# A change to a kernel

A Trainium2 kernel in raw Bass. Each change is traced through the code before it is run; then its result is given, and at the end why.

## The inputs

From the reference program:

~~~python
D_MODEL = 1024
BATCH = 1
SEQ = 1024
DEPTH = 1
DEC_BATCH = 8
DEC_SEQ = 4
PAST_LEN = 2048
PAGE_SIZE = 128
D_MIX = D_MODEL
D_RNN = D_MIX // 2
D_ATTN = D_MIX - D_RNN
N_RNN_BLOCKS = 8
RNN_BLOCK = D_RNN // N_RNN_BLOCKS
CONV_WIDTH = 4
LRU_C = 8.0
N_HEADS = 8
HEAD_DIM = D_ATTN // N_HEADS
DILATED_PATTERNS = ((128, 1), (512, 4), (2048, 16))
CLASS_BLOCK = 128
MAX_WINDOW = max(w for w, _ in DILATED_PATTERNS)
D_IN = 2 * D_RNN + 3 * D_ATTN
N_KEYS = 128
N_EXPERTS = N_KEYS * N_KEYS
PEER_HEADS = 8
PEER_QDIM = 256
PEER_HALF = PEER_QDIM // 2
PEER_TOPK = 16
PEER_TOKEN_BLOCK = 256
EPS = 1e-6
kernel_name = 'hymba_rglru_dilated_peer_step'
_drawn_inputs = setup_inputs
def setup_inputs(seed: int = 0) -> dict:
    key = jax.random.key(seed)
    ks = jax.random.split(key, 24)
    f32 = jnp.float32
    def nrm(k, shape, scale):
        return jax.random.normal(k, shape, f32) * scale
    win_buf = min(MAX_WINDOW, PAST_LEN)
    a0 = jax.random.uniform(ks[10], (DEPTH, D_RNN), f32, 0.9, 0.999)
    return {
        'x_prompt': nrm(ks[0], (BATCH, SEQ, D_MODEL), 1.0),
        'x_sample': nrm(ks[1], (DEC_BATCH, DEC_SEQ, D_MODEL), 1.0),
        'cache_k': nrm(ks[2], (DEPTH, DEC_BATCH, win_buf, N_HEADS, HEAD_DIM), 1.0),
        'cache_v': nrm(ks[3], (DEPTH, DEC_BATCH, win_buf, N_HEADS, HEAD_DIM), 1.0),
        'state_conv': nrm(ks[4], (DEPTH, DEC_BATCH, CONV_WIDTH - 1, D_RNN), 1.0),
        'state_h': nrm(ks[5], (DEPTH, DEC_BATCH, D_RNN), 0.5),
        'g_mix': 1.0 + nrm(ks[6], (DEPTH, D_MODEL), 0.05),
        'w_in': nrm(ks[7], (DEPTH, D_MODEL, D_IN), D_MODEL ** -0.5),
        'conv_w': nrm(ks[8], (DEPTH, CONV_WIDTH, D_RNN), CONV_WIDTH ** -0.5),
        'conv_b': nrm(ks[9], (DEPTH, D_RNN), 0.02),
        'w_a': nrm(ks[11], (DEPTH, N_RNN_BLOCKS, RNN_BLOCK, RNN_BLOCK), RNN_BLOCK ** -0.5),
        'b_a': nrm(ks[12], (DEPTH, D_RNN), 0.02),
        'w_x': nrm(ks[13], (DEPTH, N_RNN_BLOCKS, RNN_BLOCK, RNN_BLOCK), RNN_BLOCK ** -0.5),
        'b_x': nrm(ks[14], (DEPTH, D_RNN), 0.02),
        'lru_lambda': jnp.log(a0) - jnp.log1p(-a0),
        'g_rnn_out': 1.0 + nrm(ks[15], (DEPTH, D_RNN), 0.05),
        'g_attn_out': 1.0 + nrm(ks[16], (DEPTH, D_ATTN), 0.05),
        'w_out': nrm(ks[17], (DEPTH, D_MIX, D_MODEL), D_MIX ** -0.5),
        'g_ffn': 1.0 + nrm(ks[18], (DEPTH, D_MODEL), 0.05),
        'w_query': nrm(ks[19], (DEPTH, D_MODEL, PEER_HEADS * PEER_QDIM), D_MODEL ** -0.5),
        'sub_keys': nrm(ks[20], (DEPTH, PEER_HEADS, 2, N_KEYS, PEER_HALF), PEER_HALF ** -0.5),
        'expert_u': nrm(ks[21], (DEPTH, N_EXPERTS, D_MODEL), D_MODEL ** -0.5),
        'expert_v': nrm(ks[22], (DEPTH, N_EXPERTS, D_MODEL), PEER_HEADS ** -0.5),
        'g_final': 1.0 + nrm(ks[23], (D_MODEL,), 0.05),
    }
def setup_inputs(seed=0):
    import zlib
    import numpy as np
    out = dict(_drawn_inputs(seed))
    spreads = {}
    factors = {'b_a': 6.64, 'b_x': 6.214}
    for name, (base, spread) in spreads.items():
        noise = np.random.default_rng([zlib.crc32(name.encode()), seed]).standard_normal(out[name].shape)
        drawn = base * np.exp(spread * noise) if base else spread * noise
        out[name] = __import__('jax').numpy.asarray(drawn.astype(out[name].dtype))
    for name, factor in factors.items():
        out[name] = (out[name] * factor).astype(out[name].dtype)
    return out
~~~

## The kernel

This version passes the check below. Parts that the changes do not touch are left out, as marked.

~~~python
import math
from contextlib import ExitStack
from collections import namedtuple
from itertools import accumulate
import concourse.bass as bass
from concourse import mybir
F32, BF16, I32, U32 = mybir.dt.float32, mybir.dt.bfloat16, mybir.dt.int32, mybir.dt.uint32
ALU, ACT, AX = mybir.AluOpType, mybir.ActivationFunctionType, mybir.AxisListType
EPS = 1e-6
P = 128
HALF = 512
D = 1024
KC = D // P
DR = 512
CC = DR // P
SEQ, DB, DT = 1024, 8, 4
NS = DB * DT
NTOK = SEQ + NS
PT = SEQ // P
# ... lines 20 to 26 left out
R_CONVW, R_CONVB, R_BA, R_BX, R_LAM, R_GRNN, R_GATT, R_GMIX, R_GFFN, R_SCONV = 0, 4, 5, 6, 7, 8, 9, 10, 12, 14
R_SH = R_SCONV + DB * (CW - 1)
N_ROWS = R_SH + DB
class Shop:
    def __init__(self, nc, ctx, stage, last=True):
        self.nc, self.ctx, self.stage, self.sems, self.last = nc, ctx, stage, [], last
# ... lines 33 to 35 left out
        for n, (held, sem) in enumerate(self.sems):
# ... lines 37 to 39 left out
        for held, sem in self.sems:
# ... lines 41 to 45 left out
    def sem(self, name):
        held = self.nc.semaphore(f"{self.stage}_{name}")
        self.sems.append((held, held.__enter__()))
        return self.sems[-1][1]
def cols(tile, rows=P):
    return bass.ds(tile * P, rows)
class Constants:
    def __init__(self, nc, a, c, far, s, take, turned):
# ... lines 54 to 56 left out
        self.rows_landed, self.blocks_landed, self.gates_stored = (
            s.sem(x) for x in ("rows_landed", "blocks_landed", "gates_stored"))
# ... lines 59 to 65 stand in the diff
                (R_GMIX, a["g_mix"][0].rearrange("(r e) -> r e", e=DR)),
                (R_GFFN, a["g_ffn"][0].rearrange("(r e) -> r e", e=DR)),
# ... lines 68 to 73 stand in the diff
            for half in range(2):
                sp.dma_start(blocks[64 * half:64 * half + 64, g, :, 64 * half:64 * half + 64],
                             a[w][0].rearrange("(t two) i o -> two i t o", two=2)[half]).then_inc(self.blocks_landed, 16)
# ... lines 77 to 106 left out
    def act(self, act):
        act.wait_ge(self.params_ready, 1)
        act.wait_ge(self.step, 1)
        self.nc.scalar.activation(self.c.w2[:], self.c.w1[:], ACT.Exp, scale=-1.0).then_inc(self.exp_done, 1)
    def dve(self, dve):
        nc, c, n = self.nc, self.c, [0]
        def then(ins):
            n[0] += 1
            ins.then_inc(self.step, 1)
            dve.wait_ge(self.step, n[0])
        dve.wait_ge(self.turned_ready, 1)
        nc.vector.tensor_copy(c.par[:, :, 0:N_ROWS], self.turned[:, :, 0:N_ROWS]).then_inc(self.params_ready, 1)
        dve.wait_ge(self.params_ready, 1)
        lam = c.par[:, :, R_LAM]
        then(nc.vector.scalar_tensor_tensor(out=c.w1[:], in0=lam, scalar=-1.0, in1=lam, op0=ALU.mult, op1=ALU.max))
        for g, r in ((c.g_mix, R_GMIX), (c.g_ffn, R_GFFN)):
            then(nc.vector.tensor_copy(g[:].rearrange("p (r t) -> p r t", t=CC),
                                       c.par[:, :, r:r + 2].rearrange("p t r -> p r t")))
# ... lines 125 to 127 left out
    def take(self, name, shape, dt=F32):
        count = math.prod(shape[1:])
        words = count // 2 if dt is BF16 else count
        view = self.whole[0:shape[0], self.used:self.used + words]
        self.used += words
        assert self.used <= self.whole.shape[1], (name, self.used)
        if dt is not F32:
            view = view.bitcast(dt)
        if len(shape) == 3:
            view = view.rearrange("p (a n) -> p a n", a=shape[1])
        if len(shape) == 4:
            view = view.rearrange("p (a b n) -> p a b n", a=shape[1], b=shape[2])
        return view
Stage = namedtuple("Stage", "pool sp pe act dve")
class Doorway:
# ... lines 143 to 147 left out
    def leave(self, eng):
        eng.sem_inc(self.left, 1)
# ... lines 150 to 152 left out
    def act(self, eng, m):
        pass
    def dve(self, eng, m):
        pass
    def sp(self, eng, m):
        pass
# ... lines 159 to 161 left out
    def __init__(self, tok, first, last, cost, lead=0):
        self.tok, self.first, self.last = tok, first + lead, last
# ... lines 164 to 170 left out
    def act(self, eng, m):
        self.tok.act_to(eng, self.upto(m))
    def dve(self, eng, m):
        self.tok.dve_to(eng, self.upto(m))
    def sp(self, eng, m):
        self.tok.sp_to(eng, self.upto(m))
# ... lines 177 to 180 left out
        self.router, self.last = router, last
# ... lines 182 to 186 left out
    def act(self, eng, m):
        self.router.act_to(eng, self.upto(m))
    def dve(self, eng, m):
        if m < 0:
            self.router.dve_begin(eng)
        self.router.dve_to(eng, self.upto(m))
    def sp(self, eng, m):
        pass
    def pool(self, eng):
        self.router.pool_begin(eng)
class Ring:
    def __init__(self, s, banks):
        self.banks, self.size = banks, len(banks)
        self.made = s.sem("made")
        self.free = [s.sem(f"free{i}") for i in range(self.size)]
    def bank(self, n):
        return self.banks[n % self.size]
    def freed(self, n):
        return self.free[n % self.size]
    def room(self, eng, n):
        if n >= self.size:
            eng.wait_ge(self.freed(n), n // self.size)
    def filled(self, eng, n):
        eng.wait_ge(self.made, n + 1)
    def emptied(self, eng, n):
        eng.wait_ge(self.freed(n), n // self.size + 1)
# ... lines 213 to 218 left out
class Masks:
    def __init__(self, nc, c, far, s, take_held, take):
        self.nc, self.c, self.far = nc, c, far
        self.mult, self.bias = take_held("mult", [P, SEQ]), take_held("bias", [P, SEQ])
        self.s_mult, self.s_bias = take("s_mult", [NS, c.SK]), take("s_bias", [NS, c.SK])
        self.n_mult, self.n_bias = take("n_mult", [NS, DB, NS]), take("n_bias", [NS, DB, NS])
# ... lines 225 to 230 stand in the diff
        nc, c, dist = self.nc, self.c, self.dist
        nc.gpsimd.iota(self.jrow[:, 0:1], pattern=[[0, 1]], base=0, channel_multiplier=1).then_inc(self.iota_ready, 1)
        nc.gpsimd.iota(dist[:, 0:SEQ], pattern=[[-1, SEQ]], base=SEQ - P, channel_multiplier=1).then_inc(self.iota_ready, 1)
        pool.wait_ge(self.mask_done, 1)
        nc.gpsimd.iota(dist[0:NS, 0:HALF], pattern=[[-1, 4], [-4, P]], base=HALF,
                       channel_multiplier=0).then_inc(self.iota_ready, 1)
        nc.gpsimd.iota(dist[0:NS, HALF:c.SK], pattern=[[-1, 4], [-16, c.OLD]], base=PAST,
                       channel_multiplier=0).then_inc(self.iota_ready, 1)
# ... lines 239 to 246 stand in the diff
            ins.then_inc(self.step, 1)
            dve.wait_ge(self.step, n[0])
        def multiplicity(rows, width, out):
            di, bi, df, tm = (x[0:rows, 0:width] for x in (dist, bits, near, even))
            then(nc.vector.tensor_copy(df, di))
            then(nc.vector.tensor_scalar(out, df, 128.0, None, ALU.is_le))
            for dil, win in ((4, 512.0), (16, 2048.0)):
                then(nc.vector.tensor_single_scalar(bi, di, dil - 1, ALU.bitwise_and))
                then(nc.vector.tensor_copy(tm, bi))
                then(nc.vector.tensor_single_scalar(tm, tm, 0.0, ALU.is_equal))
                then(nc.vector.scalar_tensor_tensor(out=tm, in0=df, scalar=win, in1=tm, op0=ALU.is_le, op1=ALU.mult))
                then(nc.vector.tensor_tensor(out, out, tm, ALU.add))
# ... lines 259 to 268 stand in the diff
        for k, (width, out) in enumerate(((c.SK, self.s_mult), (DB * NS, new_mult))):
            dve.wait_ge(self.iota_ready, 4 + k)
            df = near[0:NS, 0:width]
            then(nc.vector.tensor_copy(df, dist[0:NS, 0:width]))
            then(nc.vector.tensor_scalar(df, df, self.jf[:, 0:1], None, ALU.add))
            then(nc.vector.tensor_copy(dist[0:NS, 0:width], df))
            multiplicity(NS, width, out)
            if k == 0:
                dve.sem_inc(self.mask_done, 1)
        then(nc.vector.tensor_scalar(even[0:NS, 0:DB * NS], df, self.jf[:, 0:1], None, ALU.is_le))
        then(nc.vector.tensor_tensor(new_mult, new_mult, even[0:NS, 0:DB * NS], ALU.mult))
        bias_of(self.s_bias, self.s_mult)
        bias_of(new_bias, new_mult)
        dve.sem_inc(self.kept, 1)
    def sp(self, sp):
        sp.wait_ge(self.mask_done, 1)
        for x, whole in enumerate((self.mult, self.bias)):
            sp.dma_start(self.far.mask[x], whole).then_inc(self.stored, 16)
        sp.wait_ge(self.kept, 1)
        for x, (some, new) in enumerate(((self.s_mult, self.n_mult), (self.s_bias, self.n_bias))):
            for b in range(DB):
                rows = slice(NS * (b % 4), NS * (b % 4) + NS)
                sp.dma_start(self.far.s_mask[x, b // 4, rows, 0:self.c.SK], some).then_inc(self.stored, 16)
                sp.dma_start(self.far.s_mask[x, b // 4, rows, self.c.SK:], new[:, b, :]).then_inc(self.stored, 16)
    def sp_end(self, sp):
        sp.wait_ge(self.stored, 16 * (2 + 4 * DB))
def project(nc, a, c, far, ctx, door, stage, tiles, take, banks, pace_of, first_things=None, masks=None, weights=None, here=None):
    NT = len(tiles)
    sample = tiles[-1] == PT
    first = tiles[0] == 0
    TP = (NT - 1) * P if sample else NT * P
    T = TP + (NS if sample else 0)
    base = tiles[0] * P
    size = lambda k: NS if tiles[k] == PT else P
# ... lines 303 to 306 left out
    at, cost = {}, []
    def place(key, weight):
        at[key] = len(at)
        cost.append(weight)
    for k in range(NT):
        for x in range(2):
            place(("N", k, x), 2)
# ... lines 314 to 323 left out
    if sample:
        place("L", 2)
# ... lines 326 to 347 stand in the diff
    xc_ready, a_done, gx_ready, root_done, gelu_done, c_done = (
        s.sem(x) for x in ("xc_ready", "a_done", "gx_ready", "root_done", "gelu_done", "c_done"))
    step, turned_in, q_ready, k_ready = s.sem("step"), s.sem("turned_in"), s.sem("q_ready"), s.sem("k_ready")
    y_stored, q_stored, k_stored = s.sem("y_stored"), s.sem("q_stored"), s.sem("k_stored")
# ... lines 352 to 357 stand in the diff
        pace.pool(pool)
        if first_things:
            first_things.pool(pool)
            first_things.pool_selectors(pool)
        if masks:
# ... lines 363 to 372 stand in the diff
                ring.filled(sp, at[kind, t, NCH - 1])
            sp.dma_start(w[:, o % 3, :], a["w_in_tiles"][o]).then_inc(w_landed[o % 3], 16)
        door.enter(sp)
# ... lines 376 to 382 stand in the diff
            first_things.sp_keep(sp)
        sp.dma_start(wgate, far.wgate).then_inc(wgate_landed, 16)
        pace.sp(sp, -1)
        n = 0
        for k in range(NT):
# ... lines 388 to 395 stand in the diff
                for ch in range(NCH):
# ... lines 397 to 402 left out
                if kind == "k" and t and not here:
# ... lines 404 to 408 left out
            if not here:
# ... lines 410 to 415 left out
        for k in range(NT):
# ... lines 417 to 428 left out
            sp.dma_start(dst, k_tok[0:rows, k % 2, :]).then_inc(k_out[k % 2], 16)
# ... lines 430 to 437 left out
        for sem in (k_stored,) if here else (y_stored, q_stored, k_stored):
# ... lines 439 to 442 left out
        if masks:
            masks.sp_end(sp)
    def pe_part(pe):
        if first_things:
            first_things.pe(pe)
        pace.pe(pe, -1)
        door.enter(pe)
        for k in range(NT):
            rows = size(k)
            for x in range(2):
                n = at["N", k, x]
# ... lines 454 to 460 stand in the diff
        pe.wait_ge(turned_in, 2 * NT)
        for t in range(CC):
            for o, kind in enumerate(KINDS):
                use = 4 * t + o
                pe.wait_ge(w_landed[use % 3], 16 * (use // 3 + 1))
                for ch, (lo, hi) in enumerate(CHUNKS):
                    n = at[kind, t, ch]
                    ring.room(pe, n)
                    for k in range(KC):
                        last = nc.tensor.matmul(ring.bank(n)[:, 0:hi - lo], w[:, use % 3, k * P:(k + 1) * P], xnT[:, k, lo:hi],
# ... lines 471 to 485 left out
        for k in range(NT):
# ... lines 487 to 495 left out
            for j in range(CC):
                last = nc.tensor.transpose(ring.bank(n)[0:rows, j * P:(j + 1) * P], kT[:, j, span(k)], c.ident[:])
            last.then_inc(ring.made, 1)
            pace.pe(pe, n)
        if sample:
# ... lines 501 to 503 left out
            for j in range(CC):
                last = nc.tensor.transpose(ring.bank(n)[0:36, j * P:(j + 1) * P], last_in[:, j, :], c.ident[:])
            last.then_inc(ring.made, 1)
            pace.pe(pe, n)
        ring.filled(pe, len(at) - 1)
# ... lines 509 to 529 stand in the diff
                pace.act(act, n)
                ring.filled(act, n)
                last = nc.scalar.activation(dst[:, lo:hi], ring.bank(n)[:, 0:hi - lo], ACT.Copy).then_inc(ring.freed(n), 1)
        def kept(kind, t):
            for ch in range(NCH):
                ring.emptied(act, at[kind, t, ch])
# ... lines 536 to 541 stand in the diff
        def gelu(t):
            kept("g", t)
            nc.scalar.activation(gate[:, t % 2, :], gate[:, t % 2, :], ACT.Gelu_apprx_tanh).then_inc(gelu_done, 1)
# ... lines 545 to 552 stand in the diff
        for k in range(NT):
            if k + 1 < NT:
                square(k + 1)
# ... lines 556 to 561 stand in the diff
            keep(xr_of(t), "x", t)
            if t:
# ... lines 564 to 569 left out
            if t == 0:
                act.wait_ge(sq_done, NT)
            if t >= 2 and not here:
# ... lines 573 to 575 left out
            act.sem_inc(q_ready, 1)
            if t:
                root(t - 1)
            keep(kT[:, t, :], "k", t)
            kept("k", t)
            act.sem_inc(k_ready, 1)
            for g, (buf, row) in enumerate(((gr, R_BA), (gi, R_BX))):
                for ch, (lo, hi) in enumerate(CHUNKS):
# ... lines 584 to 588 left out
                    nc.scalar.activation(buf[:, lo:hi], ring.bank(n)[:, 0:hi - lo], ACT.Sigmoid,
                                         bias=c.par[:, t, row:row + 1]).then_inc(ring.freed(n), 1)
        decay(CC - 1)
        gelu(CC - 1)
        for k in range(NT):
            if k == 2:
                root(CC - 1)
            rows, n = size(k), at["V", k]
            pace.act(act, n)
            ring.filled(act, n)
            if k >= 2 and not here:
                act.wait_ge(v_out[k % 2], 16 * (k // 2))
            nc.scalar.activation(v_of(k), ring.bank(n)[0:rows, :], ACT.Copy).then_inc(ring.freed(n), 1)
            ring.emptied(act, n)
            act.sem_inc(v_kept, 1)
# ... lines 604 to 607 left out
    def dve_part(dve):
# ... lines 609 to 611 left out
            ins.then_inc(step, 1)
            dve.wait_ge(step, done[0])
# ... lines 614 to 623 stand in the diff
            nc.vector.tensor_tensor(xnT[:, 4 * x:4 * x + 4, span(k)],
                                    ring.bank(n).rearrange("p (j n) -> p j n", j=4)[:, :, 0:rows],
# ... lines 626 to 628 left out
            dve.sem_inc(turned_in, 1)
        wts = lambda t, j: c.par[:, t, R_CONVW + j:R_CONVW + j + 1]
        def conv(t):
# ... lines 632 to 634 left out
            then(nc.vector.tensor_scalar(xc[:, 0:TP], z[:, 0:TP], wts(t, CW - 1), c.par[:, t, R_CONVB:R_CONVB + 1],
                                         ALU.mult, ALU.add))
            for j in range(CW - 2, -1, -1):
                d = CW - 1 - j
                then(nc.vector.scalar_tensor_tensor(out=xc[:, d:TP], in0=z[:, 0:TP - d], scalar=wts(t, j),
                                                    in1=xc[:, d:TP], op0=ALU.mult, op1=ALU.add))
# ... lines 641 to 659 left out
            dve.sem_inc(xc_ready, 1)
# ... lines 661 to 670 left out
        def scan(t):
            dve.wait_ge(root_done, t + 1)
            then(nc.vector.tensor_tensor(gi, gi, th, ALU.mult))
            start = 0.0 if first else c.last[:, t:t + 1]
            then(nc.vector.tensor_tensor_scan(th[:, 0:TP], gr[:, 0:TP], gi[:, 0:TP], start, ALU.mult, ALU.add))
            if sample:
                v = lambda x: x[:, TP:T].rearrange("p (b w) -> p b w", b=DB)
                prev = c.par[:, t, R_SH:R_SH + DB]
                for j in range(DT):
                    then(nc.vector.tensor_tensor(v(th)[:, :, j], v(gr)[:, :, j], prev, ALU.mult))
                    then(nc.vector.tensor_tensor(v(th)[:, :, j], v(th)[:, :, j], v(gi)[:, :, j], ALU.add))
                    prev = v(th)[:, :, j]
                then(nc.vector.tensor_copy(last_in[:, t, 27:28], th[:, TP - 1:TP]))
                then(nc.vector.tensor_copy(last_in[:, t, 28:36], prev))
            else:
                then(nc.vector.tensor_copy(c.last[:, t:t + 1], th[:, TP - 1:TP]))
            dve.wait_ge(gelu_done, t + 1)
            then(nc.vector.tensor_tensor(xr_of(t), th, gate[:, t % 2, :], ALU.mult))
            dve.sem_inc(c_done, 1)
# ... lines 690 to 709 stand in the diff
                gated(t - 1)
            pass_over("g", t)
# ... lines 712 to 715 left out
            pass_over("k", t)
            if t:
# ... lines 718 to 723 stand in the diff
            rows, n = size(k), at["K", k]
            pace.dve(dve, at["V", k])
# ... lines 726 to 728 left out
            ring.filled(dve, n)
            if k >= 2:
                dve.wait_ge(k_out[k % 2], 16 * (k // 2))
            nc.vector.tensor_copy(k_tok[0:rows, k % 2, :], ring.bank(n)[0:rows, :]).then_inc(ring.freed(n), 1)
            ring.emptied(dve, n)
            dve.sem_inc(k_kept, 1)
        if sample:
            n = at["L"]
            pace.dve(dve, n)
            ring.filled(dve, n)
            nc.vector.tensor_copy(last_rows, ring.bank(n)[0:36, :]).then_inc(ring.freed(n), 1)
            ring.emptied(dve, n)
            dve.sem_inc(last_ready, 1)
        door.leave(dve)
    return Stage(pool_part, sp_part, pe_part, act_part, dve_part)
def coefficients(nc, c, dve, then):
    w1, w2, w3 = c.w1, c.w2, c.w3
    lam = c.par[:, :, R_LAM]
    then(nc.vector.tensor_scalar(w3[:], w2[:], 2.0, None, ALU.add))
    then(nc.vector.reciprocal(w1[:], w3[:]))
    then(nc.vector.tensor_tensor(w2[:], w2[:], w1[:], ALU.mult))
    then(nc.vector.tensor_tensor(w3[:], w2[:], w2[:], ALU.mult))
    then(nc.vector.tensor_scalar(w1[:], w3[:], 1.0 / 17, 1.0 / 15, ALU.mult, ALU.add))
    for k in (13, 11, 9, 7, 5, 3, 1):
        then(nc.vector.tensor_tensor(w1[:], w1[:], w3[:], ALU.mult))
        then(nc.vector.tensor_scalar(w1[:], w1[:], 1.0 / k, None, ALU.add))
    then(nc.vector.tensor_tensor(w1[:], w1[:], w2[:], ALU.mult))
    then(nc.vector.tensor_scalar(w3[:], lam, -1.0, 0.0, ALU.mult, ALU.max))
    then(nc.vector.scalar_tensor_tensor(out=w3[:], in0=w1[:], scalar=2.0, in1=w3[:], op0=ALU.mult, op1=ALU.add))
    then(nc.vector.tensor_scalar(c.coef[:, 0, :], w3[:], -LRU_C, None, ALU.mult))
    then(nc.vector.tensor_scalar(c.coef[:, 1, :], w3[:], LRU_C, None, ALU.mult))
def attend(nc, a, c, far, ctx, door, stage, tiles, yaT, take, banks, pace_of, here=None, masks=None, fetch=None, weights=None):
    PAIRS, NT, LAG_T, LAG_O = HEADS // 2, len(tiles), 2, 3
    KL, DUOS = (tiles[-1] + 1) * P, HEADS // 2 * len(tiles)
# ... lines 763 to 765 left out
    at = {}
# ... lines 767 to 779 left out
    ring = Ring(s, banks)
    if here:
        k_of, q_of = (lambda p: here.k[:, p, :]), (lambda p: here.q[:, p, :])
        v_of = lambda p, b, h: here.v[:, b, P * p + HD * h:P * p + HD * h + HD]
        mult, bias = masks.mult[:, SEQ - KL:SEQ], masks.bias[:, SEQ - KL:SEQ]
    else:
        kT, qT = take("kT", [P, 2, KL]), take("qT", [P, 2, NT * P])
        v = take("v_pair", [P, 2, KL // P, 2 * HD])
        mult, bias = take("mult_in", [P, KL]), take("bias_in", [P, KL])
# ... lines 789 to 792 left out
    stat = take("stat_a", [P, 4, 8])
# ... lines 794 to 798 left out
    top_ready, exp_done, den_ready, rden_ready, p_ready = (
        s.sem(x) for x in ("top_ready", "exp_done", "den_ready", "rden_ready", "p_ready"))
# ... lines 801 to 804 left out
    def sp_part(sp):
# ... lines 806 to 816 left out
        sp.dma_start(bias, far.mask[1, :, SEQ - KL:SEQ]).then_inc(masks_landed, 16)
        sp.dma_start(mult, far.mask[0, :, SEQ - KL:SEQ]).then_inc(masks_landed, 16)
# ... lines 819 to 893 left out
    def act_part(act):
        def exps(d, h):
# ... lines 896 to 898 left out
            nc.scalar.activation(held(d, h), logits[:, h, 0:length(d)], ACT.Exp, scale=SCALE,
                                 bias=of(d, h, 2)).then_inc(exp_done, 1)
        def norm(d, h):
            act.wait_ge(rden_ready, 2 * d + h + 1)
            nc.scalar.activation(held(d, h), held(d, h), ACT.Copy, scale=of(d, h, 4)).then_inc(p_ready, 1)
        def keep(d, h, x):
# ... lines 905 to 908 left out
            nc.scalar.activation(slot(d, h, x)[:, 0:hi - lo], ring.bank(n)[:, 0:hi - lo],
                                 ACT.Copy).then_inc(ring.freed(n), 1)
# ... lines 911 to 913 left out
        for k in range(DUOS + LAG_O):
# ... lines 915 to 929 left out
            if k >= LAG_O:
# ... lines 931 to 933 left out
                nc.scalar.activation(yaT[:, d // NT, d % NT * P:d % NT * P + P], ring.bank(at["O", d])[:, 0:P],
                                     ACT.Copy).then_inc(ring.freed(at["O", d]), 1)
        ring.emptied(act, at["O", DUOS - 1])
        door.leave(act)
    def dve_part(dve):
        def tops(d, h, x):
            n, (lo, hi) = at["S", d, h, x], chunks(d)[x]
            ring.filled(dve, n)
            if x == 0 and d:
                dve.wait_ge(exp_done, 2 * (d - 1) + h + 1)
# ... lines 944 to 946 left out
            nc.vector.tensor_tensor_reduce(out=logits[:, h, lo:hi], in0=ring.bank(n)[:, 0:hi - lo],
                                           in1=bias[:, edge + lo:edge + hi], scale=1.0,
                                           scalar=of(d, h, x - 1) if x else -3e38, op0=ALU.add,
                                           op1=ALU.max, accum_out=of(d, h, x)).then_inc(ring.freed(n), 1)
# ... lines 951 to 954 left out
        def weigh(d, h):
            dve.wait_ge(exp_done, 2 * d + h + 1)
            nc.vector.tensor_tensor_reduce(out=held(d, h), in0=held(d, h), in1=mult[:, KL - length(d):KL], scale=1.0,
                                           scalar=0.0, op0=ALU.mult, op1=ALU.add,
                                           accum_out=of(d, h, 3)).then_inc(den_ready, 1)
            dve.wait_ge(den_ready, 2 * d + h + 1)
            nc.vector.reciprocal(of(d, h, 4), of(d, h, 3)).then_inc(rden_ready, 1)
# ... lines 962 to 988 left out
def attend_sample(nc, a, c, far, ctx, door, yaT, col0, take, banks, pace_of):
    OLD, SK, NW = c.OLD, c.SK, c.SK + NS
    ROUNDS, G, CH, VR = DB // 4, 4, 9, 3
    at = {}
# ... lines 993 to 997 left out
    ring = Ring(s, banks)
# ... lines 999 to 1001 left out
    mult, bias = take("mult_s", [P, ROUNDS, NW]), take("bias_s", [P, ROUNDS, NW])
    logits, prob = take("logits_s", [P, NW]), take("prob_s", [P, NW])
    probT, o_tok, stat = take("probT_s", [P, CH, P]), take("o_tok", [P, DR]), take("stat_s", [P, 8])
# ... lines 1005 to 1008 left out
    zeroed, q_ready, top_ready, exp_done, den_ready, rden_ready = (
        s.sem(x) for x in ("zeroed", "q_ready", "top_ready", "exp_done", "den_ready", "rden_ready"))
# ... lines 1011 to 1016 left out
    def sp_part(sp):
# ... lines 1018 to 1022 left out
        def load_values(r, t):
# ... lines 1024 to 1026 left out
            src = a["cache_v_near"][r, t] if t < 4 else a["cache_v_old"][r, t - 4]
            sp.dma_start(vbuf[0:width(t), use % VR], src).then_inc(v_landed[use % VR], 16)
        door.enter(sp)
        sp.dma_start(qs, far.z[1].rearrange("j p n -> p j n")[:, :, SEQ:NTOK]).then_inc(small_landed, 16)
        sp.dma_start(ks, far.z[2].rearrange("j p n -> p j n")[:, :, SEQ:NTOK]).then_inc(small_landed, 16)
# ... lines 1032 to 1034 left out
        sp.dma_start(bias, far.s_mask[1].rearrange("r p n -> p r n")).then_inc(masks_landed, 16)
# ... lines 1036 to 1132 left out
    def act_part(act):
# ... lines 1134 to 1136 left out
        for r in range(ROUNDS):
# ... lines 1138 to 1143 left out
            nc.scalar.activation(prob, logits, ACT.Exp, scale=SCALE, bias=stat[:, 2:3]).then_inc(exp_done, 1)
            for x, (lo, hi) in enumerate(turns):
# ... lines 1146 to 1152 left out
                nc.scalar.activation(probT[0:rows, lo:hi, :].rearrange("p t n -> p (t n)"),
                                     ring.bank(n)[0:rows, 0:(hi - lo) * P], ACT.Copy).then_inc(ring.freed(n), 1)
# ... lines 1155 to 1162 left out
            nc.scalar.activation(o_tok, ring.bank(n), ACT.Copy, scale=stat[:, 4:5]).then_inc(ring.freed(n), 1)
            ring.emptied(act, n)
            act.sem_inc(o_ready, 1)
# ... lines 1166 to 1168 left out
    def dve_part(dve):
# ... lines 1170 to 1181 left out
        for r in range(ROUNDS):
# ... lines 1183 to 1187 left out
            if r:
                dve.wait_ge(exp_done, r)
            nc.vector.tensor_tensor_reduce(out=logits[:, 0:HALF], in0=ring.bank(new), in1=bias[:, r, 0:HALF], scale=1.0,
                                           scalar=-3e38, op0=ALU.add, op1=ALU.max,
                                           accum_out=stat[:, 0:1]).then_inc(ring.freed(new), 1)
            ring.filled(dve, old)
            ring.emptied(dve, new)
            nc.vector.tensor_tensor_reduce(out=logits[:, HALF:NW], in0=ring.bank(old)[:, 0:NW - HALF],
                                           in1=bias[:, r, HALF:NW], scale=1.0, scalar=stat[:, 0:1], op0=ALU.add,
                                           op1=ALU.max, accum_out=stat[:, 1:2]).then_inc(ring.freed(old), 1)
            ring.emptied(dve, old)
            nc.vector.tensor_scalar(stat[:, 2:3], stat[:, 1:2], -SCALE, None, ALU.mult).then_inc(top_ready, 1)
            dve.wait_ge(exp_done, r + 1)
            nc.vector.tensor_tensor_reduce(out=prob, in0=prob, in1=mult[:, r, :], scale=1.0, scalar=0.0, op0=ALU.mult,
                                           op1=ALU.add, accum_out=stat[:, 3:4]).then_inc(den_ready, 1)
# ... lines 1203 to 1205 left out
            nc.vector.reciprocal(stat[:, 4:5], stat[:, 3:4]).then_inc(rden_ready, 1)
# ... lines 1207 to 1213 left out
            for half in range(2):
                rows = slice(HD * half, HD * half + HD)
                for j in range(CC):
                    src = ring.bank(n)[rows, j * P:(j + 1) * P].rearrange("p (g h w) -> p g h w", g=G, w=DT)[:, :, 2 * j + half, :]
# ... lines 1218 to 1223 left out
class OutWeights:
# ... lines 1225 to 1229 left out
    def scale(self, pool, c):
# ... lines 1231 to 1234 left out
    def load_piece(self, sp, i):
        g, j = divmod(i, CC)
        if i == 0:
            sp.dma_start(self.g_row, self.a["g_ffn"].to_broadcast((P, D))).then_inc(self.landed[2], 16)
        lo = g * DR + j * P
        sp.dma_start((self.rnn, self.att)[g][:, j, :], self.a["w_out"][0, lo:lo + P, :]).then_inc(self.landed[g], 16)
def merge(nc, a, c, far, ctx, door, stage, tiles, yaT, take, banks, pace_of, here=None, weights=None, after_first=None):
    NT = len(tiles)
    LAG_R, LAG_N = 1, 2
    rows_of_tile = lambda k: NS if tiles[k] == PT else P
    at = {}
# ... lines 1246 to 1256 left out
    ring = Ring(s, banks)
    held = weights or OutWeights(s, a, take)
    w_rnn, w_att, g_row = held.rnn, held.att, held.g_row
    x_in, x2 = take("x_in2", [P, 2, D]), take("x2", [P, 2, D])
    xn, xf = take("xn2", [P, D]), take("xf", [P, 2, D])
    sq, xt = take("sq", [P, 2 * CC, P]), take("xt_out", [P, KC, P])
    yr = None if here else take("y_rnn", [P, 3, CC, P])
    stat, nothing = take("stat_m", [P, 2, 16]), take("nothing", [P, KC, P - NS]) if tiles[-1] == PT else None
    y_landed = [s.sem(f"y_landed{i}") for i in range(3)]
    x_landed, x2_stored = ([s.sem(f"{x}{i}") for i in range(2)] for x in ("x_landed", "x2_stored"))
    rnn_scaled, att_scaled = held.scaled
    sq_ready, ms_ready, rt_done, r_ready, x2_half, x2_ready = (
        s.sem(x) for x in ("sq_ready", "ms_ready", "rt_done", "r_ready", "x2_half", "x2_ready"))
    sqb_done, msb_ready, rtb_done, rb_ready, xn_ready = (
        s.sem(x) for x in ("sqb_done", "msb_ready", "rtb_done", "rb_ready", "xn_ready"))
    xf_ready, xt_ready, xt_stored, nothing_ready = (
        s.sem(x) for x in ("xf_ready", "xt_ready", "xt_stored", "nothing_ready"))
# ... lines 1274 to 1280 left out
    def sp_part(sp):
# ... lines 1282 to 1289 left out
        def load_x(k):
            if k >= 2:
                sp.wait_ge(x2_half, 2 * (k - 1))
            src = a["x_sample"].rearrange("b t d -> (b t) d") if tiles[k] == PT else a["x_prompt"][0, cols(tiles[k]), :]
            sp.dma_start(x_in[0:rows_of_tile(k), k % 2, :], src).then_inc(x_landed[k % 2], 16)
# ... lines 1295 to 1361 left out
            n, rows = at["T", k, x], rows_of_tile(k)
# ... lines 1363 to 1383 left out
    def act_part(act):
# ... lines 1385 to 1410 left out
        if not weights:
            act.wait_ge(held.landed[0], 16 * CC)
            for j in range(CC):
                nc.scalar.activation(w_rnn[:, j, :], w_rnn[:, j, :], ACT.Copy,
                                     scale=c.par[:, j, R_GRNN:R_GRNN + 1]).then_inc(rnn_scaled, 1)
# ... lines 1416 to 1430 left out
    def dve_part(dve):
# ... lines 1432 to 1440 left out
        def product(k, x):
            n, rows, (g, half) = at["R", k, x], rows_of_tile(k), divmod(x, 2)
            part = slice(half * HALF, (half + 1) * HALF)
# ... lines 1444 to 1471 left out
            n, rows = at["T", k, x], rows_of_tile(k)
# ... lines 1473 to 1506 left out
TB = 8
BAND = 32
GROUPS = 4
# ... lines 1510 to 1519 left out
FIND = 10
VSTEPS = 16
# ... lines 1522 to 1526 left out
class Tokens:
# ... lines 1528 to 1530 left out
        sb, sem = s.sb, s.sem
        self.idx, self.gate = sb("idx", [P, NTOK], I32), sb("gate_r", [P, NTOK])
        self.u_rows, self.v_rows = sb("u_rows", [P, U_SLOTS, D]), sb("v_rows", [P, V_SLOTS, D])
        self.xn, self.sums = sb("xn_tile", [P, D]), sb("sums", [P, D])
        self.resid, self.y_out, self.gfin = sb("resid", [P, D]), sb("y_out", [P, D]), sb("gfin", [P, D])
        self.dots, self.acts, self.share, self.stat = (
            sb("dots", [P, TB]), sb("acts", [P, TB]), sb("share_w", [P, TB]), sb("y_stat", [P, 4]))
# ... lines 1538 to 1546 left out
        self.sq_done, self.ms_done, self.rt_done, self.rinv_ready = (
            sem("sq_done"), sem("ms_done"), sem("rt_done"), sem("rinv_ready"))
        self.y_ready = sem("y_ready")
        self.steps = {"pool": 0, "sp": 0, "pe": 0, "act": 0, "dve": 0}
    def span(self, who, upto):
        upto = min(upto, STEPS)
        steps = range(self.steps[who], upto)
        self.steps[who] = max(upto, self.steps[who])
# ... lines 1555 to 1559 left out
    def pool_to(self, pool, upto):
        nc, a = self.nc, self.a
        for b, t in self.span("pool", upto):
# ... lines 1563 to 1571 left out
            if b >= 0 and t % GROUPS == GROUPS - 1:
                first = TB * b + t - GROUPS + 1
# ... lines 1574 to 1585 left out
        lo, rows = tile * P, NS if tile == PT else P
# ... lines 1587 to 1609 left out
        rows = NS if tile == PT else P
# ... lines 1611 to 1629 left out
    def combine(self, pe, b, t):
# ... lines 1631 to 1634 left out
        first = TB * b + t0
# ... lines 1636 to 1682 left out
        rows = slice(block * BAND, (block + 1) * BAND)
# ... lines 1684 to 1687 left out
    def square(self, act, tile):
        rows = NS if tile == PT else P
        act.wait_ge(self.added, tile + 1)
        self.nc.scalar.activation(self.sums[0:rows, :], self.y_out[0:rows, :], ACT.Square,
                                  accum_out=self.stat[0:rows, 0:1]).then_inc(self.sq_done, 1)
    def root(self, act, tile):
        rows = NS if tile == PT else P
        act.wait_ge(self.ms_done, tile + 1)
        self.nc.scalar.activation(self.stat[0:rows, 2:3], self.stat[0:rows, 1:2], ACT.Sqrt).then_inc(self.rt_done, 1)
# ... lines 1697 to 1702 left out
    def dve_to(self, dve, upto):
        nc = self.nc
        for b, t in self.span("dve", upto):
            ub = b + 1
            if ub < NB:
# ... lines 1708 to 1711 left out
                nc.vector.tensor_tensor_reduce(
                    out=self.u_rows[:, n % U_SLOTS, :], in0=self.u_rows[:, n % U_SLOTS, :], in1=self.xb[:, n // BAND % 2, :],
                    scale=1.0, scalar=0.0, op0=ALU.mult, op1=ALU.add, accum_out=self.dots[:, t:t + 1]).then_inc(self.dot_done, 1)
# ... lines 1715 to 1731 left out
        rows = NS if tile == PT else P
# ... lines 1733 to 1737 left out
        rows = NS if tile == PT else P
# ... lines 1739 to 1741 left out
    def scale(self, dve, tile):
        nc, rows = self.nc, NS if tile == PT else P
# ... lines 1744 to 1754 left out
class Router:
# ... lines 1756 to 1758 left out
        sem, H, K = s.sem, HEADS, TOPK
# ... lines 1760 to 1771 left out
        self.wide = banks[1][:, 0:2 * P].rearrange("p (c x n) -> p c x n", c=4, x=2)
# ... lines 1773 to 1778 left out
        self.exp_in, self.exp_done, self.chosen, self.turned = sem("exp_in"), sem("exp_done"), sem("chosen"), sem("turned")
        self.at = self.cand[:, 0, 0:4 * TOPK]
        self.rest = self.left.rearrange("p a n -> p (a n)").rearrange("p (a e) -> p a e", e=P)
        self.done = [0]
        self.steps = {"sp": 0, "pe": 0, "act": 0, "dve": 0}
# ... lines 1784 to 1796 left out
    def span(self, who, upto):
        steps = range(self.steps[who], upto)
        self.steps[who] = max(upto, self.steps[who])
# ... lines 1800 to 1863 left out
    def act_spread(self, act, r, g):
        act.wait_ge(self.turned, NG * r + g + 1)
        blocks = 1 if r == PT else 4
        for x, held in enumerate((self.tok.gate, self.tok.idx)):
            here = held[:, P * r:P * r + BAND * blocks].rearrange("p (c i) -> p c i", i=BAND)
            for k in range(4):
                rows = slice(BAND * k, BAND * (k + 1))
                src = self.wide[rows, 0:blocks, x, :].rearrange("p c (i k) -> p c i k", k=4)[:, :, :, k]
# ... lines 1872 to 1972 left out
    def dve_step(self, dve, r, i):
        if i < FIND or i >= FIND + NG * VSTEPS:
            return
        g, part = divmod(i - FIND, VSTEPS)
# ... lines 1977 to 2049 left out
def program(nc, a):
# ... lines 2051 to 2054 left out
    with ExitStack() as ctx:
# ... lines 2056 to 2058 left out
        c.par, c.coef = s.sb("par", [P, CC, N_ROWS]), s.sb("coef", [P, 2, CC])
        c.g_mix, c.g_ffn = s.sb("g_mix_T", [P, KC]), s.sb("g_ffn_T", [P, KC])
        c.tail, c.last = s.sb("tail", [P, CC, CW - 1]), s.sb("last", [P, CC])
# ... lines 2062 to 2065 left out
        with ExitStack() as held:
# ... lines 2067 to 2073 left out
            here = Resident(kept.take, early)
            masks = Masks(nc, c, far, s2, kept.take, top.take)
            first_things = Constants(nc, a, c, far, s2, kept.take, pair[1])
# ... lines 2077 to 2204 left out
        rows = _np.asarray(laid.pop(name))[0].reshape(DB, PAST, DR)
# ... lines 2206 to 2225 left out
~~~

## The check

Each version is built for the chip and then run in the instruction-level simulator with its race detector on. The run must end, and the outputs must be finite and agree with the reference within bounds. A version can fail by a data race, a semaphore race, a deadlock, NaN or inf, wrong values, a read of memory that it has not written, or a refusal by the build. The simulator fills memory that was never written with NaN and refuses most reads of bytes that still belong to an earlier tile.

## Change 1, to the kernel above

~~~diff
--- before.py
+++ after.py
@@ -59,7 +59,7 @@
         self.zeroed, self.pool_step, self.turned_ready, self.params_ready = (
             s.sem(x) for x in ("zeroed", "pool_step", "turned_ready", "params_ready"))
         self.exp_done, self.step, self.chosen = s.sem("exp_done"), s.sem("const_step"), s.sem("selectors")
-    def sp(self, sp):
+    def sp_rows(self, sp):
         a = self.a
         rows = [(R_CONVW, a["conv_w"][0]), (R_CONVB, a["conv_b"]), (R_BA, a["b_a"]), (R_BX, a["b_x"]),
                 (R_LAM, a["lru_lambda"]), (R_GRNN, a["g_rnn_out"]), (R_GATT, a["g_attn_out"]),
@@ -68,6 +68,8 @@
                 (R_SCONV, a["state_conv"][0].rearrange("b w e -> (b w) e")), (R_SH, a["state_h"][0])]
         for r, src in rows:
             sp.dma_start(self.table[r:r + src.shape[0], :], src).then_inc(self.rows_landed, 16)
+    def sp_gates(self, sp):
+        a = self.a
         sp.wait_ge(self.zeroed, 1)
         blocks = self.wgate.rearrange("p (g t) i -> p g t i", g=2)
         for g, w in enumerate(("w_a", "w_x")):
@@ -225,6 +227,7 @@
         self.dist, self.bits = take("dist", [P, SEQ], I32), take("bits", [P, SEQ], I32)
         self.near, self.even = take("near", [P, SEQ]), take("even", [P, SEQ])
         self.jrow, self.jf = take("jrow", [NS, 2], I32), take("jf", [NS, 1])
+        self.steps = [0]
         self.iota_ready, self.mask_done, self.step, self.kept, self.stored = (
             s.sem(x) for x in ("iota_ready", "mask_done", "mask_step", "masks_kept", "masks_stored"))
     def pool(self, pool):
@@ -239,8 +242,8 @@
         pool.wait_ge(self.mask_done, 2)
         nc.gpsimd.iota(dist[0:NS, 0:DB * NS].rearrange("p (b n) -> p b n", b=DB), pattern=[[4, DB], [-1, NS]], base=0,
                        channel_multiplier=0).then_inc(self.iota_ready, 1)
-    def dve(self, dve):
-        nc, c, n = self.nc, self.c, [0]
+    def dve(self, dve, part):
+        nc, c, n = self.nc, self.c, self.steps
         dist, bits, near, even = self.dist, self.bits, self.near, self.even
         def then(ins):
             n[0] += 1
@@ -259,10 +262,12 @@
             then(nc.vector.scalar_tensor_tensor(out=out, in0=df, scalar=0.0, in1=out, op0=ALU.is_ge, op1=ALU.mult))
         def bias_of(bias, mult):
             then(nc.vector.tensor_scalar(bias, mult, 0.0, NEG, ALU.is_equal, ALU.mult))
-        dve.wait_ge(self.iota_ready, 2)
-        multiplicity(P, SEQ, self.mult)
-        bias_of(self.bias, self.mult)
-        dve.sem_inc(self.mask_done, 1)
+        if part == 0:
+            dve.wait_ge(self.iota_ready, 2)
+            multiplicity(P, SEQ, self.mult)
+            bias_of(self.bias, self.mult)
+            dve.sem_inc(self.mask_done, 1)
+            return
         then(nc.vector.tensor_single_scalar(self.jrow[:, 1:2], self.jrow[:, 0:1], DT - 1, ALU.bitwise_and))
         then(nc.vector.tensor_copy(self.jf, self.jrow[:, 1:2]))
         new_mult, new_bias = (x.rearrange("p b n -> p (b n)") for x in (self.n_mult, self.n_bias))
@@ -326,22 +331,26 @@
     pace = pace_of(cost)
     s = Shop(nc, ctx, stage, last=False)
     ring = Ring(s, banks)
-    x_in, xn, stat = take("x_in", [P, 2, D]), take("xn", [P, D]), take("stat", [P, 2, 4])
+    deep = 4 if here else 2
+    x_in, xn, stat = take("x_in", [P, 2, D]), take("xn", [P, D]), take("stat", [P, deep, 4])
     xnT, w, wv = take("xnT", [P, KC, T]), take("w", [P, 3, KC * P]), take("wv", [P, KC, DR])
     wgate = take("wgate_in", [P, 2 * CC, P])
     gate = take("gate_z", [P, 2, T])
     xr, qz = (here.y, here.q) if here else (take("xr", [P, 2, T]), take("qz", [P, 2, T]))
     kT = here.k if here else take("kT_z", [P, CC, T])
-    xc, gr, gi, th = (take(x, [P, T]) for x in ("xc", "gr", "gi", "th"))
+    wide = take("xc_gr_gi_th", [P, 4 * T])
+    xc, gr, gi, th = (wide[:, x * T:(x + 1) * T] for x in range(4))
     k_tok = take("k_tok", [P, 2, DR])
     v_tok = here.v if here else take("v_tok", [P, 2, DR])
     xr_of = lambda t: xr[:, t if here else t % 2, :]
     qz_of = lambda t: qz[:, t if here else t % 2, :]
     v_of = lambda k: v_tok[0:size(k), k if here else k % 2, :]
+    x_of = lambda k: wide[:, (k - 2) * D:(k - 1) * D] if here and k >= 2 else x_in[0:size(k), k % 2, :]
+    xn_of = lambda k: k_tok.rearrange("p a n -> p (a n)") if here and k % 2 else xn[0:size(k), :]
     if sample:
         hist = take("hist", [P, DB, CW - 1 + DT])
         last_in, last_rows = take("last_in", [P, CC, 36]), take("last_rows", [36, DR])
-    x_landed, w_landed = [s.sem(f"x_landed{i}") for i in range(2)], [s.sem(f"w_landed{i}") for i in range(3)]
+    x_landed, w_landed = [s.sem(f"x_landed{i}") for i in range(deep)], [s.sem(f"w_landed{i}") for i in range(3)]
     wv_landed, wgate_landed = s.sem("wv_landed"), s.sem("wgate_landed")
     sq_done, ms_ready, rt_done, rinv_ready, xn_ready = (
         s.sem(x) for x in ("sq_done", "ms_ready", "rt_done", "rinv_ready", "xn_ready"))
@@ -352,6 +361,7 @@
     v_kept, k_kept = s.sem("v_kept"), s.sem("k_kept")
     v_out, k_out = ([s.sem(f"{x}_out{i}") for i in range(2)] for x in "vk")
     last_ready, last_out = s.sem("last_ready"), s.sem("last_out")
+    coef_ready = s.sem("coef_ready") if first else None
     span = lambda k: slice(k * P, k * P + size(k))
     over = slice(base, base + T)
     def pool_part(pool):
@@ -363,10 +373,10 @@
             masks.pool(pool)
     def sp_part(sp):
         def load_x(k):
-            if k >= 2:
-                sp.wait_ge(xn_ready, k - 1)
+            if k >= deep:
+                sp.wait_ge(xn_ready, k - deep + 1)
             src = a["x_sample"].rearrange("b t d -> (b t) d") if tiles[k] == PT else a["x_prompt"][0, cols(tiles[k]), :]
-            sp.dma_start(x_in[0:size(k), k % 2, :], src).then_inc(x_landed[k % 2], 16)
+            sp.dma_start(x_of(k), src).then_inc(x_landed[k % deep], 16)
         def load_w(o):
             if o >= 3:
                 kind, t = KINDS[(o - 3) % 4], (o - 3) // 4
@@ -376,7 +386,11 @@
         load_x(0)
         load_x(1)
         if first_things:
-            first_things.sp(sp)
+            first_things.sp_rows(sp)
+        for k in range(2, deep):
+            load_x(k)
+        if first_things:
+            first_things.sp_gates(sp)
         for o in range(3):
             load_w(o)
         if first_things:
@@ -388,8 +402,8 @@
             for x in range(2):
                 pace.sp(sp, n)
                 n += 1
-            if k + 2 < NT:
-                load_x(k + 2)
+            if k + deep < NT:
+                load_x(k + deep)
         sp.dma_start(wv, a["w_v"]).then_inc(wv_landed, 16)
         for t in range(CC):
             for o, kind in enumerate(KINDS):
@@ -454,7 +468,7 @@
                 pe.wait_ge(xn_ready, k + 1)
                 ring.room(pe, n)
                 for j in range(4):
-                    last = nc.tensor.transpose(ring.bank(n)[:, j * P:j * P + rows], xn[0:rows, (4 * x + j) * P:(4 * x + j + 1) * P],
+                    last = nc.tensor.transpose(ring.bank(n)[:, j * P:j * P + rows], xn_of(k)[:, (4 * x + j) * P:(4 * x + j + 1) * P],
                                                c.ident[0:rows, 0:rows])
                 last.then_inc(ring.made, 1)
                 pace.pe(pe, n)
@@ -509,21 +523,21 @@
         door.leave(pe)
     def act_part(act):
         def square(k):
-            act.wait_ge(x_landed[k % 2], 16 * (k // 2 + 1))
+            act.wait_ge(x_landed[k % deep], 16 * (k // deep + 1))
             if k:
                 act.wait_ge(sq_done, k)
             junk = qz.rearrange("p a n -> p (a n)")[0:size(k), 0:D]
-            nc.scalar.activation(junk, x_in[0:size(k), k % 2, :], ACT.Square,
-                                 accum_out=stat[0:size(k), k % 2, 0:1]).then_inc(sq_done, 1)
+            nc.scalar.activation(junk, x_of(k), ACT.Square,
+                                 accum_out=stat[0:size(k), k % deep, 0:1]).then_inc(sq_done, 1)
         def norm(k):
             rows = size(k)
             act.wait_ge(ms_ready, k + 1)
-            nc.scalar.activation(stat[0:rows, k % 2, 2:3], stat[0:rows, k % 2, 1:2], ACT.Sqrt).then_inc(rt_done, 1)
+            nc.scalar.activation(stat[0:rows, k % deep, 2:3], stat[0:rows, k % deep, 1:2], ACT.Sqrt).then_inc(rt_done, 1)
             act.wait_ge(rinv_ready, k + 1)
-            if k:
-                ring.filled(act, at["N", k - 1, 1])
-            nc.scalar.activation(xn[0:rows, :], x_in[0:rows, k % 2, :], ACT.Copy,
-                                 scale=stat[0:rows, k % 2, 3:4]).then_inc(xn_ready, 1)
+            if k >= deep // 2:
+                ring.filled(act, at["N", k - deep // 2, 1])
+            nc.scalar.activation(xn_of(k), x_of(k), ACT.Copy,
+                                 scale=stat[0:rows, k % deep, 3:4]).then_inc(xn_ready, 1)
         def keep(dst, kind, t):
             for ch, (lo, hi) in enumerate(CHUNKS):
                 n = at[kind, t, ch]
@@ -536,6 +550,8 @@
         def decay(t):
             for ch in range(NCH):
                 ring.emptied(act, at["G", t, 0, ch])
+            if first and t == 0:
+                act.wait_ge(coef_ready, 1)
             nc.scalar.activation(th, gr, ACT.Tanh, scale=c.coef[:, 1, t:t + 1]).then_inc(a_done, 1)
             act.wait_ge(a_done, 2 * t + 1)
             nc.scalar.activation(gr, gr, ACT.Exp, scale=c.coef[:, 0, t:t + 1]).then_inc(a_done, 1)
@@ -545,8 +561,6 @@
         def root(t):
             act.wait_ge(gx_ready, t + 1)
             nc.scalar.activation(th, th, ACT.Sqrt).then_inc(root_done, 1)
-        if first_things:
-            first_things.act(act)
         pace.act(act, -1)
         door.enter(act)
         square(0)
@@ -556,6 +570,8 @@
             norm(k)
             for x in range(2):
                 pace.act(act, at["N", k, x])
+        if first_things:
+            first_things.act(act)
         for t in range(CC):
             if t >= 2 and not here:
                 act.wait_ge(y_stored, 16 * (t - 1))
@@ -614,10 +630,10 @@
         def root(k):
             rows = size(k)
             dve.wait_ge(sq_done, k + 1)
-            nc.vector.tensor_scalar(stat[0:rows, k % 2, 1:2], stat[0:rows, k % 2, 0:1], 1.0 / D, EPS,
+            nc.vector.tensor_scalar(stat[0:rows, k % deep, 1:2], stat[0:rows, k % deep, 0:1], 1.0 / D, EPS,
                                     ALU.mult, ALU.add).then_inc(ms_ready, 1)
             dve.wait_ge(rt_done, k + 1)
-            nc.vector.reciprocal(stat[0:rows, k % 2, 3:4], stat[0:rows, k % 2, 2:3]).then_inc(rinv_ready, 1)
+            nc.vector.reciprocal(stat[0:rows, k % deep, 3:4], stat[0:rows, k % deep, 2:3]).then_inc(rinv_ready, 1)
         def turned(k, x):
             rows, n = size(k), at["N", k, x]
             ring.filled(dve, n)
@@ -690,20 +706,19 @@
         def pass_over(kind, t):
             for ch in range(NCH):
                 pace.dve(dve, at[kind, t, ch])
-        if first_things:
-            first_things.dve(dve)
         pace.dve(dve, -1)
         door.enter(dve)
-        if first:
-            dve.wait_ge(first_things.exp_done, 1)
-            coefficients(nc, c, dve, then)
+        if here:
+            root(0)
+            first_things.dve(dve)
         for k in range(NT):
-            root(k)
+            if not here:
+                root(k)
+            elif k + 1 < NT:
+                root(k + 1)
             for x in range(2):
                 pace.dve(dve, at["N", k, x])
                 turned(k, x)
-        if masks:
-            masks.dve(dve)
         for t in range(CC):
             pass_over("x", t)
             if t:
@@ -718,6 +733,12 @@
                 scan(t - 1)
             for x in range(2 * NCH):
                 pace.dve(dve, at["G", t, x // NCH, x % NCH])
+            if first and t == 0:
+                dve.wait_ge(first_things.exp_done, 1)
+                coefficients(nc, c, dve, then)
+                dve.sem_inc(coef_ready, 1)
+            if masks and t < 2:
+                masks.dve(dve, t)
         gated(CC - 1)
         spread(CC - 1)
         for k in range(NT):
~~~

### Trace

1. Hunks in order.
- Constants: `sp` becomes `sp_rows` (table, `rows_landed`) and `sp_gates` (`zeroed`, `blocks`, `blocks_landed`).
- Masks: a shared `self.steps`; `dve` takes `part`, and part 0 returns after `mask_done`.
- project buffers: `deep` = 4 with `here`, else 2; `stat` is [P, deep, 4]; `wide` holds xc, gr, gi, th; `x_of` and `xn_of` choose homes in `x_in`/`wide` and `xn`/`k_tok`; there are `deep` `x_landed` semaphores; `coef_ready` is new.
- SP: `load_x` waits and slots go by `deep`; x 2 and 3 load between rows and gates.
- PE: transposes read `xn_of(k)`.
- ACT: square and norm go by `deep`; `decay(0)` waits for `coef_ready`; `first_things.act` follows the N loop.
- DVE: with `here`, `root(0)` precedes `first_things.dve`, and `root(k+1)` precedes `turned(k)`; `coefficients` and the two mask parts move into the t loop.

2. Does `x_of` stay in `wide`? The width is 4*T. With four tiles T = 512, so `wide` has 2048 columns: x_of(2) is 0:1024 (xc, gr) and x_of(3) is 1024:2048 (gi, th). More `here` tiles could overrun. The tile list sits in omitted lines of `program`; `deep = 4`, the name `early` and the slice `mult[:, SEQ - KL:SEQ]` all fit four. `k_tok` flattens to 2*512 = 1024 = D columns. Space grows by 8 words of `stat`, 32 bytes.

3. Loading. SP after `door.enter(sp)` issues x0, x1, the rows, x2, x3. No slot repeats, since `k + deep < NT` is 4 < 4, false. `square(k)` waits `x_landed[k]` for 16*(0+1) = 16, and each semaphore has one DMA. Without `here`, slots are k % 2, the wait is xn_ready k-1, and `range(2, 2)` is empty: the old schedule.

4. ACT and DVE by hand, `here`.
- ACT: square(0), square(1) after sq_done 1, then norm(0) at ms_ready 1.
- DVE: root(0) brings ms_ready and, after rt_done 1, rinv_ready to 1. Then `first_things.dve` waits `turned_ready`, which PE raises before any N work.
- DVE: root(1) needs sq_done 2, already reachable, and rt_done 2, which needs ACT past norm(0). norm(0) has no ring wait. Then turned(0).
- k = 2: norm(2) waits `ring.filled(at["N", 0, 1])`. DVE reaches root(3) after turned(1), so PE has had banks for tile 0.
- k = 3: norm(3) waits for tile 1's transposes; DVE has no root left (k+1 < 4 fails) and performs turned(3).
No circular wait appears. Each tile has its own `stat` row, so root(k+1) cannot disturb norm(k).

5. Can `xn_of` be overwritten early? Even tiles use `xn`, odd tiles `k_tok`. norm(2) rewrites `xn` after tile 0's second half is counted in `made`; norm(3) rewrites `k_tok` after tile 1's. `made` is attached to the last transpose, and the Trainium skill's TensorE page says matmuls complete in program order, so earlier transposes are covered. The later DVE write of `k_tok` follows turned(3), itself behind those reads. Two `xn_ready` increments may now be pending; both come from ACT, and the skill calls its queue strict FIFO.

6. Is `wide` reused while x is still read? DVE writes xc in conv(0) after turned(3), which waits on PE, which waited xn_ready 4, raised when norm(3) finished. ACT's gr and gi writes wait on G matmuls, and PE starts the projections only after `turned_in` 2*NT = 8. The th writes come later still, in decay. The squares' reads precede through `sq_done` and `ms_ready`. Closed.

7. What did removing `first_things.act` and `first_things.dve` from the front take away?
- `c.par` for ACT's Sigmoid bias: ACT still waits `params_ready` before the t loop.
- `c.g_mix` for `turned`: DVE finishes its copies with `then` before turned(0).
- `c.w1`: the Exp waits step 1; `coefficients` overwrites w1 only after `exp_done` 1.
- `c.coef`: ACT's first Tanh waits `coef_ready`, raised after the last `then` has waited for completion. The later Exp follows in the same queue.

8. Could that wait hang? DVE at t = 0 passes x, g, conv(0), q, k and the G paces, then needs `exp_done`, which ACT gives before its t loop. `scan(t - 1)` and `gated(t - 1)` belong to t ≥ 1. The exact place of decay(0) is omitted, but its own `emptied(at["G", 0, 0, ch])` puts it after ACT has evacuated G of t = 0, and conv(0), which feeds G, precedes `coefficients`. No cycle.

9. Masks. Part 0 waits `iota_ready` 2 and gives `mask_done` 1; the pool then issues iotas 3 and 4; part 1 waits 4, gives `mask_done` 2, and waits 5 for the last iota. With `self.steps` shared, part 1's first wait is one above part 0's last count; a fresh [0] would have let waits pass early. `jrow` is covered by part 0's wait, `near` and `even` are DVE's alone, and `df` is bound inside part 1. `self.kept` still comes last, before `door.leave(dve)`. The call of `masks.sp` is in omitted lines; the visible SP lines up to the weight loop do not hold it.

10. The PSUM tile `turned`: formerly root(0) came after its copy to `c.par`, so `xn_ready` kept PE off it. Now norm(0) may finish before that copy. Does the ring contain that bank? `Constants` is given `pair[1]`; the project's `banks` argument is omitted. Whether it is a separate pair beside the ring's banks, no printed line proves. If the bank were shared, an N transpose into it would be a PE write against a DVE read, which would need an order. `first_things.pe` itself precedes N work on the same engine.

11. New operands: ACT reads and writes SBUF F32 views, PE transposes from SBUF, and the DMA destination `wide[:, 0:1024]` steps partitions in dim 0 only. All legal.

12. Weighing. The riskiest visible access is x parked in xc/gr/gi/th, closed by `pe.wait_ge(turned_in, 2 * NT)` and turned(3). The remaining exposure is the bank of `turned`, undecided by the printed lines. No certain fault was found; a pass is expected.

Verdict before the run: it passes the check (chance of passing: 80 in 100).

### Result

The version passed the check. It also gave the right result on a Trainium2 chip.

## Why change 1 passed

A near version failed with a data race:

~~~text
RaceCondition: Single-core race (core 0)
READ(coef) without proper synchronization with prior op WRITE(coef) which is DVE instruction #49, but this READ is only synchronized with DVE instructions through #25.
Prior Instruction I-1797 : DVE TensorScalarPtr wait:S[project_early_step]>=28 out=[dt.float32@coef_set+4:[[8, 128], [1, 4]]] in=[dt.float32@w3_set:[[4, 128], [1, 4]], 8] op0=AluOpType.mult reverse0=False op1=AluOpType.bypass reverse1=False apply_transpose=False is_tensor_scalar_addr=False is_scalar_tensor_tensor=False is_tensor_tensor_scan=False negate_second_output=False  update:S[project_early_step]++1
[cut]
~~~

From that version to this one:

~~~diff
--- before.py
+++ after.py
@@ -362,4 +362,5 @@
     v_out, k_out = ([s.sem(f"{x}_out{i}") for i in range(2)] for x in "vk")
     last_ready, last_out = s.sem("last_ready"), s.sem("last_out")
+    coef_ready = s.sem("coef_ready") if first else None
     span = lambda k: slice(k * P, k * P + size(k))
     over = slice(base, base + T)
@@ -550,4 +551,6 @@
             for ch in range(NCH):
                 ring.emptied(act, at["G", t, 0, ch])
+            if first and t == 0:
+                act.wait_ge(coef_ready, 1)
             nc.scalar.activation(th, gr, ACT.Tanh, scale=c.coef[:, 1, t:t + 1]).then_inc(a_done, 1)
             act.wait_ge(a_done, 2 * t + 1)
@@ -734,4 +737,5 @@
                 dve.wait_ge(first_things.exp_done, 1)
                 coefficients(nc, c, dve, then)
+                dve.sem_inc(coef_ready, 1)
             if masks and t < 2:
                 masks.dve(dve, t)
~~~

The easiest place to break is the gap opened by moving `coefficients(nc, c, dve, then)` from the front of `dve_part` into the `t` loop. ACT reads its product in `decay`, through `scale=c.coef[:, 1, t:t + 1]` and then `scale=c.coef[:, 0, t:t + 1]`. In the kernel before the change, `coefficients` ran ahead of every `root(k)`, so ACT's wait on `ms_ready` already placed the writes behind it. After the move, `emptied` on the G chunks proves only that ACT has emptied PSUM; those matmuls depend on `xc_ready`, which DVE raises before `coefficients`.

The near version lacks `coef_ready`. Its message names DVE #49, a multiply by 8 into `coef_set+4`. That fits the last write, `c.coef[:, 1, :]` by `LRU_C`. `coefficients` issues 24 instructions, and #49 minus #25 is 24, so the reader was probably ordered only up to the start of that function. The message does not print the reader; it is likely the Tanh of `decay(0)`.

Here `dve.sem_inc(coef_ready, 1)` follows the last `then`, which waits for the write's completion, and `act.wait_ge(coef_ready, 1)` precedes the first read. Later reads follow on the same queue. The rule, from the code and the message, is that a cross-engine read needs a wait that covers the write. The near version on a chip: not run.

The trace in hindsight. Step 7 decided it: it lists `c.coef` among the things the move exposed and closes it with `coef_ready`, the line whose absence made the near version race. Step 8 shows that the new wait closes no cycle. Step 12 names x parked in `wide` as the riskiest access, while the near version's run points to `coef`.

Step 2's four tiles, step 8's place of `decay(0)` and step 10's bank of `turned` rested on left-out lines. The pass shows no overrun, no hang and no race reported there in the simulator; the chip run gave the right result, which does not by itself prove that the bank is separate.

To carry over. When a producer is moved later on its engine, list each reader on other engines and find the wait that used to cover the write; if that wait is now raised before the producer, a new one is needed between the last write's completion and the first read.
